# A change to a kernel

A Trainium2 kernel in raw Bass. Each change is traced through the code before it is run; then its result is given, and at the end why.

## The inputs

From the reference program:

~~~python
D_MODEL = 1024
BATCH = 1
SEQ = 128
DEPTH = 1
DEC_BATCH = 1
DEC_SEQ = 512
PAST_LEN = 128
GRID_W = 64
HEAD_DIM = 64
NA_HEADS = D_MODEL // (2 * HEAD_DIM)
DIFF_HEADS = D_MODEL // (4 * HEAD_DIM)
NA_WIDTH = NA_HEADS * HEAD_DIM
DIFF_WIDTH = DIFF_HEADS * 2 * HEAD_DIM
MIX_WIDTH = NA_WIDTH + DIFF_WIDTH
QKV_WIDTH = 3 * NA_WIDTH + 3 * DIFF_WIDTH
NA_WIN_H = 8
NA_WIN_W = 16
N_EXPERTS = 16
EC_CAPACITY_FACTOR = 2
D_FF = int(math.ceil(8 * D_MODEL / 3 / 128)) * 128
ROPE_THETA = 10000.0
Q_BLOCK = 128
NORM_EPS = 1e-5
NEG_INF = -1e30
DEEPNORM_ALPHA = (2.0 * DEPTH) ** 0.25
DEEPNORM_BETA = (8.0 * DEPTH) ** -0.25
kernel_name = "hybrid_na_diffattn_ec_moe_dit_step"
~~~

The reference program's inputs, by name, type and shape:

~~~text
x_prompt: float32 [1, 128, 1024]
x_sample: float32 [1, 512, 1024]
cache_na_k: float32 [1, 1, 8, 128, 64]
cache_na_v: float32 [1, 1, 8, 128, 64]
cache_diff_k: float32 [1, 1, 4, 2, 128, 64]
cache_diff_v: float32 [1, 1, 4, 128, 128]
c: float32 [1, 1024]
c_ctx: float32 [1024]
w_ada: float32 [1, 1024, 6144]
b_ada: float32 [1, 6144]
w_in: float32 [1, 1024, 3072]
w_out: float32 [1, 1024, 1024]
na_rel_bias: float32 [1, 8, 15, 31]
lambda_q1: float32 [1, 64]
lambda_k1: float32 [1, 64]
lambda_q2: float32 [1, 64]
lambda_k2: float32 [1, 64]
subln_g: float32 [1, 128]
ln1_g: float32 [1, 1024]
ln1_b: float32 [1, 1024]
ln2_g: float32 [1, 1024]
ln2_b: float32 [1, 1024]
w_router: float32 [1, 1024, 16]
w_gate: float32 [1, 16, 1024, 2816]
w_up: float32 [1, 16, 1024, 2816]
w_down: float32 [1, 16, 2816, 1024]
~~~

## The kernel

This version passes the check below. Parts that the changes do not touch are left out, as marked.

~~~python
import math
from contextlib import ExitStack
import numpy as np
import concourse.bass as bass
# ... lines 5 to 10 stand in the diff
D = 1024
KT = D // P
CTX = 128
LAT = 512
TOK = CTX + LAT
TT = TOK // P
GRID = 64
ROWS = LAT // GRID
HD = 64
GROUPS = 4
WIN_H, WIN_W = 8, 16
DR = 2 * WIN_H - 1
DC = 2 * WIN_W - 1
BX = DR + 1
E = 16
# ... lines 26 to 38 stand in the diff
PER_PAIR = 2 * 3 * NC_F
EXPERT_CHUNKS = E * 3 * NC_F
PAIRS = E // 2
ALPHA = 2.0 ** 0.25
# ... lines 43 to 45 left out
NEG = -1e30
PRIMED = 1
class Tally:
    def __init__(self, sem):
        self.sem, self.base, self.i, self.per, self.k = sem, 0, None, 0, 0
# ... lines 51 to 67 left out
def build(nc, a):
    ctx = ExitStack()
    with ctx:
# ... lines 71 to 87 stand in the diff
        iota1 = take(CAP_L)
        subg = take(P)
        lam_s = take(8)
        cosT = take(LAT)
# ... lines 92 to 99 left out
        rms = take(3 * 20).rearrange("p (c n) -> p c n", c=3)
        xT = take(KT * TOK).rearrange("p (k t) -> p k t", k=KT)
# ... lines 102 to 158 stand in the diff
        tokens_landed = sem("tokens_landed")
        landed = [sem(f"chunk_landed{i}") for i in range(RING)]
        chunk_used = sem("chunk_used")
# ... lines 162 to 166 left out
        def issue(eng, n):
            if n >= RING:
                eng.wait_ge(chunk_used, n - RING + 1)
            src = chunk_source(n) if n < FIRST_EXPERT_CHUNK else a["w_exp"][n - FIRST_EXPERT_CHUNK]
            eng.dma_start(ring[:, n % RING, :], src).then_inc(landed[n % RING], 16)
        def arrived(eng, n):
            eng.wait_ge(landed[n % RING], 16 * (n // RING + 1))
        def chain(ins):
            ins.then_inc(dve_own.sem, 1)
            dve_own.k += 1
            nc.vector.wait_ge(dve_own.sem, dve_own.value())
        def layer_norm(eng, x, var_sem, std_sem, t):
            for c in range(2):
                chain(eng.bn_stats(bnst[:, c, :], x[:, c * 512:(c + 1) * 512]))
            chain(eng.bn_aggr(bnag[:, 0:2], bnst))
            eng.tensor_scalar(bnag[:, 1:2], bnag[:, 1:2], EPS, None, ALU.add).then_inc(var_sem, 1)
            eng.wait_ge(std_sem, t + 1)
            chain(eng.reciprocal(bnag[:, 3:4], bnag[:, 2:3]))
            chain(eng.tensor_scalar(x, x, bnag[:, 0:1], bnag[:, 3:4], ALU.subtract, ALU.mult))
# ... lines 186 to 190 left out
        o_done = sem("o_done")
        k_stored = sem("k_stored")
# ... lines 193 to 198 stand in the diff
        tab_copied = sem("tab_copied")
        tab_stored = sem("tab_stored")
# ... lines 201 to 203 left out
        gates_stored = sem("gates_stored")
        h_done = sem("h_done")
        CK = 4
# ... lines 207 to 210 left out
        with nc.Block() as block:
            @block.sync
            def _(eng):
                for primed in (v_ready, negmax_ready, o_ready, p_ready, pt_copied, o_done, k_stored, v_stored,
                               scat_ready, scat_added):
                    eng.sem_inc(primed, PRIMED)
                for dst, name in CONSTS:
                    eng.dma_start(dst, a[name]).then_inc(const_landed, 16)
                eng.dma_start(colhot[0:DC], a["colhot"]).then_inc(const_landed, 16)
                eng.wait_ge(rpb_zero, 1)
                eng.dma_start(rpbT[0:DC, 0:2 * GROUPS * DR], a["rpbT"].rearrange("c h r -> c (h r)")).then_inc(const_landed, 16)
                eng.dma_start(lam_in, a["lambdas"].partition_broadcast(P)).then_inc(const_landed, 16)
                eng.dma_start(subg, a["subln_g"].partition_broadcast(P)).then_inc(const_landed, 16)
                for n in range(RING):
                    issue(eng, n)
                eng.dma_start(xT, a["xT"]).then_inc(tokens_landed, 16)
                for n in range(RING, ADA_CHUNKS + RING):
                    issue(eng, n)
            @block.gpsimd
            def _(eng):
                eng.memset(rpbT, 0.0).then_inc(rpb_zero, 1)
                eng.wait_ge(tab_copied, 2 * GRID // CK)
                for g in range(GROUPS):
                    eng.dma_start(bias_scratch[g], tables[:, 2 * g:2 * g + 2].rearrange("p h x c -> p (h x c)")
# ... lines 235 to 245 stand in the diff
                eng.wait_ge(const_landed, 16 * n_const)
                eng.wait_ge(wide_zero, 1)
                eng.activation(silu_w[:, :, 0:2], silu_c, ACT.Silu).then_inc(silu_done, 1)
                eng.wait_ge(mod_done, 1)
                eng.wait_ge(tokens_landed, 16)
                for k in range(0, KT, 2):
                    for v, t0, t1 in ((0, 0, CTX), (1, CTX, TOK)):
                        eng.activation(xT[:, k, t0:t1], xT[:, k, t0:t1], ACT.Identity,
                                       bias=modT[:, 0, k, v:v + 1], scale=modT[:, 1, k, v:v + 1]
                                       ).then_inc(h_done, 1)
            @block.tensor
            def _(eng):
# ... lines 258 to 268 left out
                for n in range(ADA_CHUNKS):
                    arrived(eng, n)
                    if n >= 4:
                        eng.wait_ge(ada_added, n - 3)
# ... lines 273 to 279 stand in the diff
            def _(eng):
                eng.wait_ge(const_landed, 16 * n_const)
                eng.memset(silu_w.rearrange("p k v -> p (k v)"), 0.0).then_inc(wide_zero, 1)
                chain(eng.memset(tables.rearrange("p h x c -> p (h x c)"), 0.0))
                for b in range(GRID // CK):
                    eng.wait_ge(tab_ready, b + 1)
                    for half in range(2):
                        p0 = 64 * half
                        src = ps[p0:p0 + 64, b % 4, :].rearrange("p (c n) -> p c n", c=CK)[:, :, 0:2 * GROUPS * DR]
                        dst = tables[p0:p0 + 64, :, half:half + DR, b * CK:(b + 1) * CK]
                        m = mask[p0:p0 + 64, b * CK:(b + 1) * CK].unsqueeze(1).unsqueeze(1)
                        eng.tensor_tensor(dst, src.rearrange("p c (h r) -> p h r c", r=DR),
                                          m.broadcast_to([64, 2 * GROUPS, DR, CK]), ALU.add).then_inc(tab_copied, 1)
                for m in range(2):
                    chain(eng.tensor_tensor_reduce(lam_tmp, lam_in[:, 2 * m, :], lam_in[:, 2 * m + 1, :], 1.0, 0.0,
                                                   ALU.mult, ALU.add, lam_s[:, m:m + 1]))
# ... lines 296 to 302 stand in the diff
                eng.wait_ge(ada_added, ADA_CHUNKS)
                for m in (1, 4):
                    ins = eng.tensor_scalar(modT[:, m], modT[:, m], 1.0, None, ALU.add)
# ... lines 306 to 310 left out
                for k in range(1, KT, 2):
# ... lines 312 to 317 stand in the diff
        bias_landed = sem("bias_landed")
# ... lines 319 to 331 left out
        with nc.Block() as block:
            @block.sync
            def _(eng):
# ... lines 335 to 398 left out
                    def turn(u):
                        kind, h, t, n, steps = U[u]
                        if kind == "na":
                            eng.wait_ge(p_ready, i * S_STEPS + steps[0] + 1 + PRIMED)
                        else:
                            eng.wait_ge(a_ready, i * TT + t + 1)
                        if u >= 1:
                            eng.wait_ge(pt_copied, i * NU + u + PRIMED)
                        for c in range(n // P):
                            mm = eng.transpose(ps[:, 4 + c // 4, (c % 4) * P:(c % 4 + 1) * P],
                                               Pb[:, steps[0] % 4, c * P:(c + 1) * P], ident)
                        mm.then_inc(pt_ready, 1)
# ... lines 411 to 468 left out
            def _(eng):
# ... lines 470 to 474 left out
                with eng.Fori(0, GROUPS) as i:
# ... lines 476 to 481 left out
                    for n, x in enumerate((qdf, kdf)):
# ... lines 483 to 488 left out
                        if n == 0:
                            for p0, x2 in ((0, qdfm[0]), (64, qdfm[1])):
                                eng.tensor_copy(x2[p0:p0 + 64, 0:CTX], x[p0:p0 + 64, 0:CTX])
                                ins = eng.tensor_tensor(x2[p0:p0 + 64, CTX:TOK], lat[p0:p0 + 64], tmp[p0:p0 + 64], ALU.add)
# ... lines 493 to 514 left out
                    def combine(u):
                        kind, h, t, n, steps = U[u]
                        s0, s1 = steps[0], steps[-1]
# ... lines 518 to 526 left out
                    def outputs(u):
                        kind, h, t, n, steps = U[u]
                        eng.wait_ge(o_ready, i * NU + u + 1 + PRIMED)
                        w = HD if kind == "na" else 2 * HD
                        off = 64 * h if kind == "na" else LAT
                        eng.tensor_scalar(O[:, t, bass.ds(i * P + off, w)], ps[:, 6 + u % 2, h * HD:h * HD + w], rec[:, u, 0:1],
                                          None, ALU.mult).then_inc(o_done, 1)
                    for k in range(NU + 2):
# ... lines 535 to 537 left out
                            combine(k - 1)
# ... lines 539 to 544 stand in the diff
        o_scaled = sem("o_scaled")
# ... lines 546 to 558 left out
        afft_ready = sem("afft_ready")
# ... lines 560 to 573 stand in the diff
                    issue(eng, n)
                eng.wait_ge(x1_done, TT)
                eng.dma_start(lnG, a["ln2_g"].partition_broadcast(P)).then_inc(route_landed, 16)
                eng.dma_start(lnB, a["ln2_b"].partition_broadcast(P)).then_inc(route_landed, 16)
            @block.tensor
            def _(eng):
# ... lines 580 to 613 left out
                for t in range(TT):
                    mm = eng.transpose(ps[0:E, t // 4, (t % 4) * P:(t % 4 + 1) * P], aff[:, t, :], ident)
                mm.then_inc(afft_ready, 1)
                eng.wait_ge(rank_done, 1)
# ... lines 618 to 627 stand in the diff
                eng.activation(rms[:, 1, :], rms[:, 0, :], ACT.Sqrt).then_inc(rms_rt, 1)
                for t in range(TT):
# ... lines 630 to 632 left out
                    eng.activation(OT.rearrange("p k t -> p (k t)"), ps[:, 0:2, :].rearrange("p b n -> p (b n)"),
                                   ACT.Copy).then_inc(ot_copied, 1)
                    eng.wait_ge(var_ready, t + 1)
                    eng.activation(bnag[:, 2:3], bnag[:, 1:2], ACT.Sqrt).then_inc(std_ready, 1)
                for t in range(TT):
# ... lines 638 to 641 left out
                    for k in range(KT):
                        ins = eng.activation(h2T[:, k, :], ps[:, 4 + k // 4, (k % 4) * P:(k % 4 + 1) * P], ACT.Identity,
                                             bias=modT[:, 3, k, v:v + 1], scale=modT[:, 4, k, v:v + 1])
# ... lines 645 to 652 stand in the diff
                for t in range(TT):
                    for h in range(GROUPS):
                        part = O[:, t, LAT + h * P:LAT + (h + 1) * P]
                        ins = eng.tensor_tensor_reduce(scr[:, 0:P], part, part, 1.0 / P, EPS, ALU.mult, ALU.add,
# ... lines 657 to 665 left out
                for t in range(TT):
                    for h in range(GROUPS):
                        part = O[:, t, LAT + h * P:LAT + (h + 1) * P]
                        ins = eng.scalar_tensor_tensor(out=part, in0=part, scalar=rms[:, 2, n:n + 1], in1=subg,
# ... lines 670 to 673 left out
                for t in range(TT):
# ... lines 675 to 682 left out
                    ins = eng.scalar_tensor_tensor(out=x1[:, t, :], in0=x1[:, t, :], scalar=ALPHA, in1=scr,
# ... lines 684 to 711 left out
                eng.tensor_tensor(rank[0:E], work[0:E], picked[0:E], ALU.mult).then_inc(rank_done, 1)
                eng.wait_ge(pos_ready, 1)
                chain(eng.tensor_copy(pos, ps[:, 2, 0:TT * E].rearrange("p (t e) -> p t e", t=TT)))
# ... lines 715 to 740 stand in the diff
                with eng.Fori(0, rounds) as r:
                    for m in range(RING):
                        n = first + m
                        eng.wait_ge(chunk_used, r * RING + (n - RING + 1))
                        eng.dma_start(ring[:, n % RING, :], a["w_exp"][r * RING + (n - FIRST_EXPERT_CHUNK)]
# ... lines 746 to 913 stand in the diff
    j = np.arange(P)
    rot = np.zeros((P, P), np.float32)
# ... lines 916 to 921 left out
    half = HD // 2
# ... lines 923 to 929 left out
    c0 = np.clip(w - WIN_W // 2, 0, GRID - WIN_W)
    inside = (w[None, :] >= c0[:, None]) & (w[None, :] < c0[:, None] + WIN_W)
    mask = np.where(inside, 0.0, NEG).astype(np.float32)
    x = np.arange(P)
    hot = (x[None, :] == (GRID + WIN_W - 1) - np.arange(DC)[:, None]).astype(np.float32)
    return {
# ... lines 936 to 940 left out
        "iota1": np.tile(np.arange(1, CAP_L + 1, dtype=np.float32), (P, 1)),
        "colhot": hot,
    }
def kernel(**inputs):
# ... lines 945 to 947 left out
    def rows_to_chunks(w, cols):
        return w.reshape(KT, P, -1, cols).transpose(2, 1, 0, 3)
    tokens = np.concatenate([x["x_prompt"][0], x["x_sample"][0]], axis=0)
# ... lines 951 to 961 stand in the diff
    v_df = x["cache_diff_v"][0, 0]
# ... lines 963 to 998 left out
~~~

## The check

Each version is built for the chip and then run in the instruction-level simulator with its race detector on. The run must end, and the outputs must be finite and agree with the reference within bounds. A version can fail by a data race, a semaphore race, a deadlock, NaN or inf, wrong values, a read of memory that it has not written, or a refusal by the build. The simulator fills memory that was never written with NaN and refuses most reads of bytes that still belong to an earlier tile.

## Change 1, to the kernel above

~~~diff
--- before.py
+++ after.py
@@ -5,6 +5,7 @@
 from concourse import mybir
 from concourse.alu_op_type import AluOpType as ALU
 F32 = mybir.dt.float32
+F32R = mybir.dt.float32r
 ACT = mybir.ActivationFunctionType
 AX_X = mybir.AxisListType.X
 P = 128
@@ -26,13 +27,14 @@
 CAP_L = 2 * LAT // E
 CAP_C = 2 * CTX // E
 CAP = CAP_L + CAP_C
-CAPW = 96
+STREAM = 96
+SPLIT_PRIMED = 2
 FF = 2816
 FT = FF // P
 CW = 2048
 FPC = 2
 NC_F = FT // FPC
-RING = 11
+RING = 6
 ADA_CHUNKS = 24
 OUT_CHUNKS = 4
 FIRST_EXPERT_CHUNK = ADA_CHUNKS + OUT_CHUNKS
@@ -71,17 +73,14 @@
         def sem(name):
             return ctx.enter_context(nc.semaphore(name))
         ring = ctx.enter_context(nc.sbuf_tensor("ring", [P, RING, CW], F32))
-        ARENA = 30600
-        arena = ctx.enter_context(nc.sbuf_tensor("arena", [P, ARENA], F32))
         ps = ctx.enter_context(nc.psum_tensor("ps", [P, 8, 512], F32))
         bias_scratch = nc.dram_tensor("bias_scratch", [GROUPS, P, 2 * BX * GRID], F32, kind="Internal").ap()
-        gate_scratch = nc.dram_tensor("gate_scratch", [2, KT, P], F32, kind="Internal").ap()
-        top = [0]
-        def take(n):
-            at = top[0]
-            top[0] += n
-            assert top[0] <= ARENA, top[0]
-            return arena[:, at:at + n]
+        gate_scratch = nc.dram_tensor("gate_scratch", [2, 2, KT, P], F32, kind="Internal").ap()
+        places = [ctx]
+        count = [0]
+        def take(n, dtype=F32):
+            count[0] += 1
+            return places[-1].enter_context(nc.sbuf_tensor(f"place{count[0]}", [P, n], dtype))[:, :]
         ident = take(P)
         modT = take(6 * KT * 2).rearrange("p (m k v) -> p m k v", m=6, k=KT)
         wroute = take(KT * E).rearrange("p (k e) -> p k e", k=KT)
@@ -102,57 +101,6 @@
         x1 = xT.rearrange("p k t -> p (k t)").rearrange("p (t d) -> p t d", t=TT)
         O = take(TT * D).rearrange("p (t d) -> p t d", t=TT)
         facc = O
-        rest = top[0]
-        win = take(3 * CW).rearrange("p (s k n) -> p s k n", s=3, k=KT)
-        bias = take(2 * BX * GRID).rearrange("p (h x c) -> p h x c", h=2, x=BX)
-        qna = [take(TOK) for _ in range(2)]
-        kna = take(TOK + CTX)
-        qdfm = [take(TOK) for _ in range(2)]
-        kdf = take(TOK + CTX)
-        V = take((TT + 1) * 256).rearrange("p (t n) -> p t n", t=TT + 1)
-        Pb = take(4 * 640).rearrange("p (b n) -> p b n", b=4)
-        PT = take(2 * 640).rearrange("p (b n) -> p b n", b=2)
-        qdf = PT[:, 0, :]
-        kout = take(256)
-        top[0] = rest
-        tables = take(2 * GROUPS * BX * GRID).rearrange("p (h x c) -> p h x c", h=2 * GROUPS, x=BX)
-        mask = take(GRID)
-        colhot = take(P)
-        rpbT = take(P)
-        lam_in = take(4 * HD).rearrange("p (m d) -> p m d", m=4)
-        lam_tmp = take(HD)
-        silu_w = take(KT * CAPW).rearrange("p (k v) -> p k v", k=KT)
-        top[0] = rest
-        selL = take(4 * E * CAP_L).rearrange("p (t e s) -> p t e s", t=4, e=E)
-        selC = take(E * CAP_C).rearrange("p (e s) -> p e s", e=E)
-        aff = take(TT * E).rearrange("p (t e) -> p t e", t=TT)
-        selGC = take(E * CAP_C)
-        GTc = take(2 * P).rearrange("p (a t) -> p a t", a=2)
-        lnG = take(D)
-        lnB = take(D)
-        rest2 = top[0]
-        G1 = take(2 * D).rearrange("p (v d) -> p v d", v=2)
-        OT = take(D).rearrange("p (k t) -> p k t", k=KT)
-        h2T = take(D).rearrange("p (k t) -> p k t", k=KT)
-        amax = take(TT)
-        asum = take(TT)
-        affT = take(TOK)
-        work = take(TOK)
-        picked = take(TOK)
-        rank = take(TOK)
-        zeros = take(TOK)
-        top8 = take(8)
-        pos = take(TT * E).rearrange("p (t e) -> p t e", t=TT)
-        scr = take(D)
-        top[0] = rest2
-        selG = take(4 * 2 * CAP_L).rearrange("p (t e s) -> p t e s", t=4, e=2)
-        GT = take(LAT)
-        XT = take(KT * 2 * CAPW).rearrange("p (k e s) -> p k e s", k=KT, e=2)
-        H = take(2 * FT * CAPW).rearrange("p (e f s) -> p e f s", e=2, f=FT)
-        YT = take(KT * P).rearrange("p (k s) -> p k s", k=KT)
-        YcT = take(KT * E * CAP_C).rearrange("p (k s) -> p k s", k=KT)
-        Y = take(D)
-        sg = take(2 * FPC * CAPW).rearrange("p (b f s) -> p b f s", b=2, f=FPC)
         def weights(slot):
             return ring[:, slot, :].rearrange("p (k n) -> p k n", k=KT)
         const_landed = sem("const_landed")
@@ -193,6 +141,14 @@
         v_stored = sem("v_stored")
         scat_ready = sem("scat_ready")
         scat_added = sem("scat_added")
+        places.append(ctx.enter_context(ExitStack()))
+        tables = take(2 * GROUPS * BX * GRID).rearrange("p (h x c) -> p h x c", h=2 * GROUPS, x=BX)
+        mask = take(GRID)
+        colhot = take(P)
+        rpbT = take(P)
+        lam_in = take(4 * HD).rearrange("p (m d) -> p m d", m=4)
+        lam_tmp = take(HD)
+        silu_w = take(KT * STREAM).rearrange("p (k v) -> p k v", k=KT)
         silu_done = sem("silu_done")
         mod_done = sem("mod_done")
         tab_ready = sem("tab_ready")
@@ -235,11 +191,12 @@
                                   ).then_inc(tab_stored, 16)
                 eng.wait_ge(mod_done, 1)
                 with nc.allow_non_contiguous_dma(reason="8 KiB turned from columns into rows"):
-                    for v in range(2):
-                        for k in range(KT):
-                            eng.dma_start(gate_scratch[v, k].unsqueeze(1), modT[:, 2, k, v:v + 1]
-                                          ).then_inc(gates_stored, 16)
-                eng.wait_ge(gates_stored, 16 * 2 * KT)
+                    for n, m in enumerate((2, 5)):
+                        for v in range(2):
+                            for k in range(KT):
+                                eng.dma_start(gate_scratch[n, v, k].unsqueeze(1), modT[:, m, k, v:v + 1]
+                                              ).then_inc(gates_stored, 16)
+                eng.wait_ge(gates_stored, 16 * 4 * KT)
                 eng.wait_ge(tab_stored, 16 * GROUPS)
             @block.scalar
             def _(eng):
@@ -273,7 +230,7 @@
                     w = weights(n % RING)
                     for j in range(2):
                         for k in range(KT):
-                            mm = eng.matmul(ps[:, 4 + n % 4, j * CAPW:(j + 1) * CAPW], w[:, k, j * P:(j + 1) * P],
+                            mm = eng.matmul(ps[:, 4 + n % 4, j * STREAM:(j + 1) * STREAM], w[:, k, j * P:(j + 1) * P],
                                             silu_w[:, k, :], start=(k == 0), stop=(k == KT - 1))
                     mm.then_inc(chunk_used, 1)
             @block.vector
@@ -296,7 +253,7 @@
                 flat, b_flat = modT.rearrange("p m k v -> p (m k) v"), badaT.rearrange("p m k -> p (m k)")
                 for n in range(ADA_CHUNKS):
                     eng.wait_ge(chunk_used, n + 1)
-                    src = ps[:, 4 + n % 4, 0:2 * CAPW].rearrange("p (j c) -> p j c", j=2)[:, :, 0:2]
+                    src = ps[:, 4 + n % 4, 0:2 * STREAM].rearrange("p (j c) -> p j c", j=2)[:, :, 0:2]
                     eng.tensor_tensor(flat[:, 2 * n:2 * n + 2, :], src,
                                       b_flat[:, 2 * n:2 * n + 2].unsqueeze(2).broadcast_to([P, 2, 2]), ALU.add
                                       ).then_inc(ada_added, 1)
@@ -312,6 +269,19 @@
                     for v, t0, t1 in ((0, 0, CTX), (1, CTX, TOK)):
                         eng.tensor_scalar(xT[:, k, t0:t1], xT[:, k, t0:t1], modT[:, 1, k, v:v + 1],
                                           modT[:, 0, k, v:v + 1], ALU.mult, ALU.add).then_inc(h_done, 1)
+        places.pop().close()
+        places.append(ctx.enter_context(ExitStack()))
+        win = take(3 * CW).rearrange("p (s k n) -> p s k n", s=3, k=KT)
+        bias = take(2 * BX * GRID).rearrange("p (h x c) -> p h x c", h=2, x=BX)
+        qna = [take(TOK) for _ in range(2)]
+        kna = take(TOK + CTX)
+        qdfm = [take(TOK) for _ in range(2)]
+        kdf = take(TOK + CTX)
+        V = take((TT + 1) * 256).rearrange("p (t n) -> p t n", t=TT + 1)
+        Pb = take(4 * 640).rearrange("p (b n) -> p b n", b=4)
+        PT = take(2 * 640).rearrange("p (b n) -> p b n", b=2)
+        qdf = PT[:, 0, :]
+        kout = take(256)
         U, S_STEPS = units()
         NU = len(U)
         win_landed = [sem(f"win_landed{i}") for i in range(3)]
@@ -539,6 +509,26 @@
                         if k >= 2:
                             outputs(k - 2)
                 dve_own.leave(GROUPS)
+        places.pop().close()
+        selL = take(4 * E * CAP_L).rearrange("p (t e s) -> p t e s", t=4, e=E)
+        selC = take(E * CAP_C).rearrange("p (e s) -> p e s", e=E)
+        aff = take(TT * E).rearrange("p (t e) -> p t e", t=TT)
+        lnG = take(D)
+        lnB = take(D)
+        places.append(ctx.enter_context(ExitStack()))
+        G1 = take(2 * D).rearrange("p (v d) -> p v d", v=2)
+        OT = take(D).rearrange("p (k t) -> p k t", k=KT)
+        h2T = take(D).rearrange("p (k t) -> p k t", k=KT)
+        amax = take(TT)
+        asum = take(TT)
+        affT = take(TOK)
+        work = take(TOK)
+        picked = take(TOK)
+        rank = take(TOK)
+        zeros = take(TOK)
+        top8 = take(8)
+        pos = take(TT * E).rearrange("p (t e) -> p t e", t=TT)
+        scr = take(D)
         route_landed = sem("route_landed")
         rms_sq = sem("rms_sq")
         rms_rt = sem("rms_rt")
@@ -560,14 +550,12 @@
         rank_done = sem("rank_done")
         pos_ready = sem("pos_ready")
         sel_done = sem("sel_done")
-        gtc_ready = sem("gtc_ready")
-        gtc_copied = sem("gtc_copied")
         NT = TT * GROUPS
         with nc.Block() as block:
             @block.sync
             def _(eng):
                 eng.dma_start(x1, a["x"].rearrange("t p d -> p t d")).then_inc(route_landed, 16)
-                eng.dma_start(G1, gate_scratch.rearrange("v k p -> v (k p)").partition_broadcast(P)).then_inc(route_landed, 16)
+                eng.dma_start(G1, gate_scratch[0].rearrange("v k p -> v (k p)").partition_broadcast(P)).then_inc(route_landed, 16)
                 eng.dma_start(lnG, a["ln1_g"].partition_broadcast(P)).then_inc(route_landed, 16)
                 eng.dma_start(lnB, a["ln1_b"].partition_broadcast(P)).then_inc(route_landed, 16)
                 for n in range(ADA_CHUNKS + RING, ADA_CHUNKS + RING + OUT_CHUNKS):
@@ -618,10 +606,6 @@
                 for t in range(TT):
                     mm = eng.transpose(ps[:, 2, t * E:(t + 1) * E], rank[0:E, t * P:(t + 1) * P], ident[0:E, 0:E])
                 mm.then_inc(pos_ready, 1)
-                eng.wait_ge(sel_done, 1)
-                for c in range(2):
-                    mm = eng.transpose(ps[:, 3, c * P:(c + 1) * P], selGC[:, c * P:(c + 1) * P], ident)
-                mm.then_inc(gtc_ready, 1)
             @block.scalar
             def _(eng):
                 eng.wait_ge(rms_sq, 1)
@@ -645,8 +629,6 @@
                     ins.then_inc(h2_done, 1)
                 eng.wait_ge(logit_sub, 1)
                 eng.activation(aff, aff, ACT.Exp).then_inc(aff_exp, 1)
-                eng.wait_ge(gtc_ready, 1)
-                eng.activation(GTc.rearrange("p a t -> p (a t)"), ps[:, 3, 0:256], ACT.Copy).then_inc(gtc_copied, 1)
             @block.vector
             def _(eng):
                 n = 0
@@ -715,26 +697,46 @@
                 for t in range(1, TT):
                     eng.tensor_tensor(selL[:, t - 1], pos[:, t, :].unsqueeze(2).broadcast_to([P, E, CAP_L]),
                                       iota1.unsqueeze(1).broadcast_to([P, E, CAP_L]), ALU.is_equal)
-                chain(eng.tensor_tensor(selC, pos[:, 0, :].unsqueeze(2).broadcast_to([P, E, CAP_C]),
-                                        iota1[:, 0:CAP_C].unsqueeze(1).broadcast_to([P, E, CAP_C]), ALU.is_equal))
-                eng.tensor_tensor(selGC.rearrange("p (e s) -> p e s", e=E), selC,
-                                  aff[:, 0, :].unsqueeze(2).broadcast_to([P, E, CAP_C]), ALU.mult
+                eng.tensor_tensor(selC, pos[:, 0, :].unsqueeze(2).broadcast_to([P, E, CAP_C]),
+                                  iota1[:, 0:CAP_C].unsqueeze(1).broadcast_to([P, E, CAP_C]), ALU.is_equal
                                   ).then_inc(sel_done, 1)
+        places.pop().close()
+        selG = take(TT * CAP).rearrange("p (t s) -> p t s", t=TT)
+        GT = take(TOK)
+        X = take(2 * KT * CAP).rearrange("p (e k s) -> p e k s", e=2, k=KT)
+        hid = take(2 * 256).rearrange("p (b n) -> p b n", b=2)
+        sg = take(2 * 256).rearrange("p (b n) -> p b n", b=2)
+        Y = take(D)
+        wH, wL = (take(2 * CW, F32R).rearrange("p (b n) -> p b n", b=2) for _ in range(2))
+        xH, xL = (take(2 * KT * CAP, F32R).rearrange("p (e k s) -> p e k s", e=2, k=KT) for _ in range(2))
+        hH, hL = (take(FT * CAP, F32R).rearrange("p (f s) -> p f s", f=FT) for _ in range(2))
         gather_ready = sem("gather_ready")
-        gather_done = sem("gather_done")
+        x_done = sem("x_done")
+        xh_done = sem("xh_done")
+        xsplit_done = sem("xsplit_done")
         selg_done = sem("selg_done")
         gt_ready = sem("gt_ready")
         gt_copied = sem("gt_copied")
+        wh_done = sem("wh_done")
+        piece_used = sem("piece_used")
         silu_ready = sem("silu_ready")
         h_ready = sem("h_ready")
-        yt_done = sem("yt_done")
-        y_ready = sem("y_ready")
+        ht_ready = sem("ht_ready")
+        hh_done = sem("hh_done")
+        hsplit_done = sem("hsplit_done")
         y_copied = sem("y_copied")
         acc_zero = sem("acc_zero")
-        C2 = 2 * NC_F
+        PIECES = 3 * NC_F
+        S10 = 2 * TT
+        G_BANKS = (6, 7, 3)
+        def split_count(j, m):
+            return j * PER_PAIR + (FIRST_EXPERT_CHUNK + m + 1)
+        def used_count(j, m):
+            return j * PER_PAIR + (m + 1 + SPLIT_PRIMED)
         with nc.Block() as block:
             @block.sync
             def _(eng):
+                eng.sem_inc(piece_used, SPLIT_PRIMED)
                 first = ADA_CHUNKS + OUT_CHUNKS + RING
                 rounds = (FIRST_EXPERT_CHUNK + EXPERT_CHUNKS - first) // RING
                 assert first + rounds * RING == FIRST_EXPERT_CHUNK + EXPERT_CHUNKS
@@ -746,168 +748,189 @@
                                       ).then_inc(landed[n % RING], 16)
             @block.tensor
             def _(eng):
-                eng.wait_ge(gtc_copied, 1)
+                def three(out, xh, xl, wh, wl, start, stop):
+                    eng.matmul(out, xh, wh, start=start, stop=False)
+                    eng.matmul(out, xh, wl, start=False, stop=False)
+                    return eng.matmul(out, xl, wh, start=False, stop=stop)
                 with eng.Fori(0, PAIRS) as j:
+                    eng.wait_ge(scat_added, j * 2 * S10 + PRIMED)
                     for k in range(KT):
-                        bank, c0 = k // 3, (k % 3) * 2 * CAP
+                        bank, c0 = G_BANKS[k // 3], (k % 3) * 2 * CAP
                         for t in range(1, TT):
                             eng.matmul(ps[:, bank, c0:c0 + 2 * CAP_L], x1[:, t, k * P:(k + 1) * P],
                                        selL[:, t - 1, bass.ds(j * 2, 2), :], start=(t == 1), stop=(t == TT - 1))
                         mm = eng.matmul(ps[:, bank, c0 + 2 * CAP_L:c0 + 2 * CAP], x1[:, 0, k * P:(k + 1) * P],
                                         selC[:, bass.ds(j * 2, 2), :], start=True, stop=True)
                     mm.then_inc(gather_ready, 1)
-                    eng.wait_ge(selg_done, j + 1)
-                    for t in range(4):
-                        mm = eng.transpose(ps[:, 3, t * P:(t + 1) * P], selG[:, t].rearrange("p e s -> p (e s)"), ident)
-                    mm.then_inc(gt_ready, 1)
-                    eng.wait_ge(gather_done, j * 2 * KT + 2 * KT)
+                    eng.wait_ge(x_done, j * 2 * KT + 2 * KT)
+                    eng.wait_ge(xsplit_done, j + 1)
+                    def turn(e, q):
+                        eng.wait_ge(h_ready, j * 2 * NC_F + e * NC_F + q + 1)
+                        if (e, q) >= (0, 2):
+                            eng.wait_ge(hsplit_done, j * 2 * NC_F + e * NC_F + q - 1)
+                        for f in range(FPC):
+                            mm = eng.transpose(ps[:, 2 + q % 2, f * P:f * P + CAP], hid[0:CAP, q % 2, f * P:(f + 1) * P],
+                                               ident[0:CAP, 0:CAP])
+                        mm.then_inc(ht_ready, 1)
                     for e in range(2):
-                        for c in range(NC_F):
-                            q = e * NC_F + c
-                            if q >= 2:
-                                eng.wait_ge(h_ready, j * C2 + q - 1)
-                            for w in range(2):
-                                m = e * 3 * NC_F + 2 * c + w
-                                n = FIRST_EXPERT_CHUNK + m
-                                eng.wait_ge(landed[n % RING], j * (16 * PER_PAIR // RING) + 16 * (n // RING + 1))
+                        eng.wait_ge(selg_done, j * 2 + e + 1)
+                        if e == 1:
+                            eng.wait_ge(hsplit_done, j * 2 * NC_F + NC_F)
+                        for t in range(TT):
+                            out = ps[0:CAP, 2, 0:P] if t == 0 else ps[0:CAP, 3, (t - 1) * P:t * P]
+                            mm = eng.transpose(out, selG[:, t, :], ident)
+                        mm.then_inc(gt_ready, 1)
+                        eng.wait_ge(gt_copied, j * 2 + e + 1)
+                        for p in range(PIECES):
+                            m = e * PIECES + p
+                            b = m % 2
+                            if p < 2 * NC_F:
+                                q, half = p // 2, p % 2
+                                if half == 0 and (e, q) >= (0, 2):
+                                    eng.wait_ge(h_ready, j * 2 * NC_F + e * NC_F + q - 1)
+                                eng.wait_ge(chunk_used, split_count(j, m))
+                                for k in range(KT // 2):
+                                    kk = half * (KT // 2) + k
+                                    mm = three(ps[0:CAP, q % 2, :], xH[:, e, kk, :], xL[:, e, kk, :],
+                                               wH[:, b, k * 512:(k + 1) * 512], wL[:, b, k * 512:(k + 1) * 512],
+                                               kk == 0, kk == KT - 1)
+                            else:
+                                c = p - 2 * NC_F
+                                eng.wait_ge(hsplit_done, j * 2 * NC_F + e * NC_F + c + 1)
+                                if e == 1 and c == 0:
+                                    eng.wait_ge(y_copied, j * 2 + 1)
+                                eng.wait_ge(chunk_used, split_count(j, m))
                                 for f in range(FPC):
-                                    c0 = (w * FPC + f) * CAPW
-                                    for k in range(KT):
-                                        mm = eng.matmul(ps[:, q % 2, c0:c0 + CAPW],
-                                                        weights(n % RING)[:, k, f * P:(f + 1) * P], XT[:, k, e, :],
-                                                        start=(k == 0), stop=(k == KT - 1))
-                                mm.then_inc(chunk_used, 1)
+                                    for d in range(2):
+                                        w0 = f * D + d * 512
+                                        mm = three(ps[0:CAP, 4 + d, :], hH[:, c * FPC + f, :], hL[:, c * FPC + f, :],
+                                                   wH[:, b, w0:w0 + 512], wL[:, b, w0:w0 + 512],
+                                                   c == 0 and f == 0, c == NC_F - 1 and f == FPC - 1)
+                            mm.then_inc(piece_used, 1)
+                            if p % 2 == 1 and 3 <= p <= 2 * NC_F + 1:
+                                turn(e, (p - 3) // 2)
+                        eng.wait_ge(y_copied, j * 2 + e + 1)
+                        for s in range(S10):
+                            if e or s >= 2:
+                                eng.wait_ge(scat_added, j * 2 * S10 + e * S10 + s - 1 + PRIMED)
+                            eng.matmul(ps[:, 6 + s % 2, :], GT[0:CAP, (s // 2) * P:(s // 2 + 1) * P],
+                                       Y[0:CAP, (s % 2) * 512:(s % 2 + 1) * 512], start=True, stop=True
+                                       ).then_inc(scat_ready, 1)
+            @block.scalar
+            def _(eng):
+                with eng.Fori(0, PAIRS) as j:
+                    eng.wait_ge(x_done, j * 2 * KT + 2 * KT)
+                    flat = "p e k s -> p (e k s)"
+                    eng.activation(xH.rearrange(flat), X.rearrange(flat), ACT.Copy).then_inc(xh_done, 1)
+                    for e in range(2):
+                        for p in range(PIECES):
+                            m = e * PIECES + p
+                            n = FIRST_EXPERT_CHUNK + m
+                            eng.wait_ge(landed[n % RING], j * (16 * PER_PAIR // RING) + 16 * (n // RING + 1))
+                            eng.wait_ge(piece_used, used_count(j, m - 2))
+                            eng.activation(wH[:, m % 2, :], ring[:, n % RING, :], ACT.Copy).then_inc(wh_done, 1)
+                            if p == 1:
+                                eng.wait_ge(gt_ready, j * 2 + e + 1)
+                                eng.activation(GT[0:CAP, 0:P], ps[0:CAP, 2, 0:P], ACT.Copy)
+                                eng.activation(GT[0:CAP, P:TOK], ps[0:CAP, 3, :], ACT.Copy).then_inc(gt_copied, 1)
+                            if p % 2 == 1 and 3 <= p <= 2 * NC_F + 1:
+                                q = (p - 3) // 2
+                                qq = e * NC_F + q
+                                eng.wait_ge(piece_used, used_count(j, m - 2))
+                                if qq >= 2:
+                                    eng.wait_ge(h_ready, j * 2 * NC_F + qq - 1)
+                                eng.activation(sg[0:CAP, q % 2, :], ps[0:CAP, q % 2, 0:256], ACT.Silu
+                                               ).then_inc(silu_ready, 1)
+                            if p % 2 == 1 and 5 <= p <= 2 * NC_F + 3:
+                                q = (p - 5) // 2
+                                eng.wait_ge(ht_ready, j * 2 * NC_F + e * NC_F + q + 1)
+                                src = ps[:, 2 + q % 2, 0:256].rearrange("p (f s) -> p f s", f=FPC)
+                                eng.activation(hH[:, q * FPC:(q + 1) * FPC, :], src[:, :, 0:CAP], ACT.Copy
+                                               ).then_inc(hh_done, 1)
+                        eng.wait_ge(piece_used, used_count(j, (e + 1) * PIECES - 1))
+                        eng.activation(Y[0:CAP], ps[0:CAP, 4:6, :].rearrange("p b n -> p (b n)"), ACT.Copy
+                                       ).then_inc(y_copied, 1)
+            @block.vector
+            def _(eng):
+                eng.memset(facc.rearrange("p t d -> p (t d)"), 0.0).then_inc(acc_zero, 1)
+                eng.memset(selG.rearrange("p t s -> p (t s)"), 0.0).then_inc(acc_zero, 1)
+                eng.wait_ge(acc_zero, 2)
+                with eng.Fori(0, PAIRS) as j:
+                    def scatter_matrix(e):
                         if e == 1:
-                            eng.wait_ge(yt_done, j * 8 + 4)
-                        for c in range(NC_F):
-                            q = e * NC_F + c
-                            m = e * 3 * NC_F + 2 * NC_F + c
-                            n = FIRST_EXPERT_CHUNK + m
-                            eng.wait_ge(h_ready, j * C2 + q + 1)
-                            eng.wait_ge(landed[n % RING], j * (16 * PER_PAIR // RING) + 16 * (n // RING + 1))
-                            wd = ring[:, n % RING, :].rearrange("p (f d) -> p f d", f=FPC)
-                            for f in range(FPC):
-                                ft = c * FPC + f
-                                for k in range(KT):
-                                    mm = eng.matmul(ps[:, 4 + k // 4, (k % 4) * CAPW:(k % 4 + 1) * CAPW],
-                                                    wd[:, f, k * P:(k + 1) * P], H[:, e, ft, :],
-                                                    start=(ft == 0 and k % 4 == 0), stop=(ft == FT - 1),
-                                                    skip_group_check=True)
-                            mm.then_inc(chunk_used, 1)
-                    eng.wait_ge(yt_done, j * 8 + 8)
-                    eng.wait_ge(scat_added, j * 8 + PRIMED)
-                    for k in range(KT):
-                        mm = eng.transpose(ps[:, 6 + k // 4, (k % 4) * P:(k % 4 + 1) * P], YT[:, k, :], ident)
-                    mm.then_inc(y_ready, 1)
-                    eng.wait_ge(y_copied, j + 1)
-                    eng.wait_ge(gt_copied, j + 1)
-                    for s in range(8):
-                        if s >= 2:
-                            eng.wait_ge(scat_added, j * 8 + s - 1 + PRIMED)
-                        eng.matmul(ps[:, 6 + s % 2, :], GT[:, (s // 2) * P:(s // 2 + 1) * P],
-                                   Y[:, (s % 2) * 512:(s % 2 + 1) * 512], start=True, stop=True
-                                   ).then_inc(scat_ready, 1)
-            @block.scalar
-            def _(eng):
-                with eng.Fori(0, PAIRS) as j:
-                    eng.wait_ge(gt_ready, j + 1)
-                    eng.wait_ge(scat_ready, j * 8 + PRIMED)
-                    eng.activation(GT, ps[:, 3, :], ACT.Copy).then_inc(gt_copied, 1)
-                    for q in range(C2):
-                        e, c = q // NC_F, q % NC_F
-                        eng.wait_ge(chunk_used, j * PER_PAIR + ADA_CHUNKS + OUT_CHUNKS + e * 3 * NC_F + 2 * c + 2)
-                        if q >= 2:
-                            eng.wait_ge(h_ready, j * C2 + q - 1)
-                        eng.activation(sg[:, q % 2].rearrange("p f s -> p (f s)"), ps[:, q % 2, 0:FPC * CAPW], ACT.Silu
-                                       ).then_inc(silu_ready, 1)
-                    eng.wait_ge(y_ready, j + 1)
-                    eng.activation(Y, ps[:, 6:8, :].rearrange("p b n -> p (b n)"), ACT.Copy).then_inc(y_copied, 1)
-            @block.vector
-            def _(eng):
-                chain(eng.memset(XT.rearrange("p k e s -> p (k e s)"), 0.0))
-                eng.memset(facc.rearrange("p t d -> p (t d)"), 0.0).then_inc(acc_zero, 1)
-                eng.wait_ge(acc_zero, 1)
-                with eng.Fori(0, PAIRS) as j:
-                    eng.tensor_tensor(selG, selL[:, :, bass.ds(j * 2, 2), :],
-                                      aff[:, 1:TT, bass.ds(j * 2, 2)].unsqueeze(3).broadcast_to([P, 4, 2, CAP_L]),
-                                      ALU.mult).then_inc(selg_done, 1)
+                            eng.wait_ge(gt_ready, j * 2 + 1)
+                        ea = j * 2 + e
+                        eng.tensor_tensor(selG[:, 0, CAP_L:CAP].unsqueeze(1), selC[:, bass.ds(ea, 1), :],
+                                          aff[:, 0, bass.ds(ea, 1)].unsqueeze(2).broadcast_to([P, 1, CAP_C]), ALU.mult)
+                        eng.tensor_tensor(selG[:, 1:TT, 0:CAP_L].unsqueeze(2), selL[:, :, bass.ds(ea, 1), :],
+                                          aff[:, 1:TT, bass.ds(ea, 1)].unsqueeze(3).broadcast_to([P, 4, 1, CAP_L]),
+                                          ALU.mult).then_inc(selg_done, 1)
+                    scatter_matrix(0)
                     eng.wait_ge(gather_ready, j + 1)
                     for k in range(KT):
-                        bank, c0 = k // 3, (k % 3) * 2 * CAP
+                        bank, c0 = G_BANKS[k // 3], (k % 3) * 2 * CAP
                         for v, b0, n, s0 in ((1, c0, CAP_L, 0), (0, c0 + 2 * CAP_L, CAP_C, CAP_L)):
                             src = ps[:, bank, b0:b0 + 2 * n].rearrange("p (e s) -> p e s", e=2)
-                            eng.tensor_scalar(XT[:, k, :, s0:s0 + n], src, modT[:, 4, k, v:v + 1],
-                                              modT[:, 3, k, v:v + 1], ALU.mult, ALU.add).then_inc(gather_done, 1)
+                            eng.tensor_scalar(X[:, :, k, s0:s0 + n], src, modT[:, 4, k, v:v + 1],
+                                              modT[:, 3, k, v:v + 1], ALU.mult, ALU.add).then_inc(x_done, 1)
+                    eng.wait_ge(xh_done, j + 1)
+                    eng.tensor_tensor(xL, X, xH.bitcast(F32), ALU.subtract).then_inc(xsplit_done, 1)
                     for e in range(2):
-                        for c in range(NC_F):
-                            q = e * NC_F + c
-                            eng.wait_ge(silu_ready, j * C2 + q + 1)
-                            eng.tensor_tensor(H[:, e, c * FPC:(c + 1) * FPC, :], sg[:, q % 2],
-                                              ps[:, q % 2, FPC * CAPW:2 * FPC * CAPW].rearrange("p (f s) -> p f s", f=FPC),
-                                              ALU.mult).then_inc(h_ready, 1)
-                        eng.wait_ge(chunk_used, j * PER_PAIR + ADA_CHUNKS + OUT_CHUNKS + (e + 1) * 3 * NC_F)
-                        for b in range(2):
-                            src = ps[:, 4 + b, 0:4 * CAPW].rearrange("p (k s) -> p k s", k=4)
-                            g = modT[:, 5, 4 * b:4 * b + 4, :]
-                            eng.tensor_tensor(YT[:, 4 * b:4 * b + 4, e * CAP_L:(e + 1) * CAP_L], src[:, :, 0:CAP_L],
-                                              g[:, :, 1:2].broadcast_to([P, 4, CAP_L]), ALU.mult).then_inc(yt_done, 1)
-                            eng.tensor_tensor(YcT[:, 4 * b:4 * b + 4, bass.ds(j * 2 * CAP_C + e * CAP_C, CAP_C)],
-                                              src[:, :, CAP_L:CAP], g[:, :, 0:1].broadcast_to([P, 4, CAP_C]),
-                                              ALU.mult).then_inc(yt_done, 1)
-                    for s in range(8):
-                        eng.wait_ge(scat_ready, j * 8 + s + 1 + PRIMED)
-                        dst = facc[:, 1 + s // 2, (s % 2) * 512:(s % 2 + 1) * 512]
-                        eng.tensor_tensor(dst, ps[:, 6 + s % 2, :], dst, ALU.add).then_inc(scat_added, 1)
-        yc_ready = sem("yc_ready")
-        yc_copied = sem("yc_copied")
-        cscat_ready = sem("cscat_ready")
-        cacc_done = sem("cacc_done")
+                        for p in range(PIECES):
+                            m = e * PIECES + p
+                            n = FIRST_EXPERT_CHUNK + m
+                            eng.wait_ge(wh_done, j * PER_PAIR + m + 1)
+                            eng.tensor_tensor(wL[:, m % 2, :], ring[:, n % RING, :], wH[:, m % 2, :].bitcast(F32),
+                                              ALU.subtract).then_inc(chunk_used, 1)
+                            if e == 0 and p == 4:
+                                scatter_matrix(1)
+                            if p % 2 == 1 and 3 <= p <= 2 * NC_F + 1:
+                                q = (p - 3) // 2
+                                eng.wait_ge(silu_ready, j * 2 * NC_F + e * NC_F + q + 1)
+                                if (e, q) >= (0, 2):
+                                    eng.wait_ge(ht_ready, j * 2 * NC_F + e * NC_F + q - 1)
+                                eng.tensor_tensor(hid[0:CAP, q % 2, :], sg[0:CAP, q % 2, :],
+                                                  ps[0:CAP, q % 2, 256:512], ALU.mult).then_inc(h_ready, 1)
+                            if p % 2 == 1 and 5 <= p <= 2 * NC_F + 3:
+                                q = (p - 5) // 2
+                                eng.wait_ge(hh_done, j * 2 * NC_F + e * NC_F + q + 1)
+                                src = ps[:, 2 + q % 2, 0:256].rearrange("p (f s) -> p f s", f=FPC)
+                                eng.tensor_tensor(hL[:, q * FPC:(q + 1) * FPC, :], src[:, :, 0:CAP],
+                                                  hH[:, q * FPC:(q + 1) * FPC, :].bitcast(F32), ALU.subtract
+                                                  ).then_inc(hsplit_done, 1)
+                        for s in range(S10):
+                            eng.wait_ge(scat_ready, j * 2 * S10 + e * S10 + s + 1 + PRIMED)
+                            dst = facc[:, s // 2, (s % 2) * 512:(s % 2 + 1) * 512]
+                            eng.tensor_tensor(dst, ps[:, 6 + s % 2, :], dst, ALU.add).then_inc(scat_added, 1)
         var2_ready = sem("var2_ready")
         std2_ready = sem("std2_ready")
         y_done = sem("y_done")
         stored = sem("stored")
+        g2_landed = sem("g2_landed")
+        G2 = selL.rearrange("p t e s -> p (t e s)")[:, 0:2 * D].rearrange("p (v d) -> p v d", v=2)
         with nc.Block() as block:
             @block.sync
             def _(eng):
-                for n, t in enumerate((1, 2, 3, 4, 0)):
-                    eng.wait_ge(y_done, n + 1)
+                eng.dma_start(G2, gate_scratch[1].rearrange("v k p -> v (k p)").partition_broadcast(P)
+                              ).then_inc(g2_landed, 16)
+                for t in range(TT):
+                    eng.wait_ge(y_done, t + 1)
                     eng.dma_start(a["y"][t], x1[:, t, :]).then_inc(stored, 16)
                 eng.wait_ge(stored, 16 * TT)
-            @block.tensor
-            def _(eng):
-                for c in range(2):
-                    if c:
-                        eng.wait_ge(yc_copied, 1)
-                    for k in range(KT):
-                        mm = eng.transpose(ps[:, k // 4, (k % 4) * P:(k % 4 + 1) * P], YcT[:, k, c * P:(c + 1) * P], ident)
-                    mm.then_inc(yc_ready, 1)
-                    eng.wait_ge(yc_copied, c + 1)
-                    for s in range(2):
-                        mm = eng.matmul(ps[:, 2 + s, :], GTc[:, c, :], Y[:, s * 512:(s + 1) * 512],
-                                        start=(c == 0), stop=(c == 1))
-                    mm.then_inc(cscat_ready, 1)
             @block.scalar
             def _(eng):
-                for c in range(2):
-                    eng.wait_ge(yc_ready, c + 1)
-                    if c:
-                        eng.wait_ge(cscat_ready, 1)
-                    eng.activation(Y, ps[:, 0:2, :].rearrange("p b n -> p (b n)"), ACT.Copy).then_inc(yc_copied, 1)
                 for t in range(TT):
                     eng.wait_ge(var2_ready, t + 1)
                     eng.activation(bnag[:, 2:3], bnag[:, 1:2], ACT.Sqrt).then_inc(std2_ready, 1)
             @block.vector
             def _(eng):
                 eng.wait_ge(route_landed, 16 * 6)
-                for n, t in enumerate((1, 2, 3, 4, 0)):
-                    x = x1[:, t, :]
-                    if t == 0:
-                        eng.wait_ge(cscat_ready, 2)
-                        mix = ps[:, 2:4, :].rearrange("p b n -> p (b n)")
-                    else:
-                        mix = facc[:, t, :]
-                    chain(eng.scalar_tensor_tensor(out=x, in0=x, scalar=ALPHA, in1=mix, op0=ALU.mult, op1=ALU.add))
-                    layer_norm(eng, x, var2_ready, std2_ready, n)
+                eng.wait_ge(g2_landed, 16)
+                for t in range(TT):
+                    x, f = x1[:, t, :], facc[:, t, :]
+                    chain(eng.tensor_tensor(f, f, G2[:, min(t, 1), :], ALU.mult))
+                    chain(eng.scalar_tensor_tensor(out=x, in0=x, scalar=ALPHA, in1=f, op0=ALU.mult, op1=ALU.add))
+                    layer_norm(eng, x, var2_ready, std2_ready, t)
                     chain(eng.tensor_tensor(x, x, lnG, ALU.mult))
                     eng.tensor_tensor(x, x, lnB, ALU.add).then_inc(y_done, 1)
 def constants():
@@ -951,11 +974,11 @@
     w_in = x["w_in"][0].reshape(KT, P, 6, GROUPS, P)
     w_in = np.stack([w_in[:, :, [0, 1]], w_in[:, :, [3, 4]], w_in[:, :, [2, 5]]], axis=0)
     w_in = w_in.transpose(4, 0, 2, 1, 3, 5).reshape(GROUPS, 3, P, KT, 256)
-    gate = x["w_gate"][0].reshape(E, KT, P, NC_F, 256).transpose(0, 3, 2, 1, 4).reshape(E, NC_F, 1, P, CW)
-    up = x["w_up"][0].reshape(E, KT, P, NC_F, 256).transpose(0, 3, 2, 1, 4).reshape(E, NC_F, 1, P, CW)
+    gate_up = np.stack([x["w_gate"][0].reshape(E, 2, KT // 2, P, NC_F, 256),
+                        x["w_up"][0].reshape(E, 2, KT // 2, P, NC_F, 256)], axis=0)
+    gate_up = gate_up.transpose(1, 5, 2, 4, 3, 0, 6).reshape(E, 2 * NC_F, P, CW)
     down = x["w_down"][0].reshape(E, NC_F, FPC, P, D).transpose(0, 1, 3, 2, 4).reshape(E, NC_F, P, CW)
-    gu = np.concatenate([gate, up], axis=2).reshape(E, 2 * NC_F, P, CW)
-    w_exp = np.concatenate([gu, down], axis=1).reshape(EXPERT_CHUNKS, P, CW)
+    w_exp = np.concatenate([gate_up, down], axis=1).reshape(EXPERT_CHUNKS, P, CW)
     k_na = x["cache_na_k"][0, 0].reshape(GROUPS, 2, CTX, HD).transpose(0, 1, 3, 2).reshape(GROUPS, P, CTX)
     k_df = x["cache_diff_k"][0, 0].transpose(0, 1, 3, 2).reshape(GROUPS, P, CTX)
     v_na = x["cache_na_v"][0, 0].reshape(GROUPS, 2, CTX, HD).transpose(0, 2, 1, 3).reshape(GROUPS, CTX, P)
~~~

### Trace

1. Hunks in diff order.
- Names: `F32R` is added, `CAPW` becomes `STREAM`, `SPLIT_PRIMED = 2` is new, and `RING` goes 11 → 6.
- SBUF: the arena gives way to one tensor per `take`, held in nested ExitStacks. `gate_scratch` gains a leading 2.
- Block 1: 32 gate DMAs; `STREAM` slices.
- Block 2 tiles, then block 3 tiles; the `selGC`/`GTc` transposes and `gtc_*` go; `G1` reads `gate_scratch[0]`.
- Expert block: rewritten. Weights move, and tokens are stationary. There are high/low F32R splits on scalar and vector, and new banks 6, 7, 3 (gather), 0/1 (gate and up), 2/3 (transposes), 4/5 (down), 6/7 (scatter).
- Last block: the prompt scatter goes, and `G2` is loaded over `selL`.
- Host: the gate/up packing changes.

2. Space. The ring is 6·2048 = 12288 floats. The old bound `top[0] <= ARENA` with the old expert phase (6992 + 11264 = 18256) caps the persistent part at 30600 − 18256 = 12344. The new expert phase keeps `selL` 4096, `selC` 256, `aff` 80, `lnG` and `lnB` 2048 = 6480. It adds 400 + 640 + 1280 + 512 + 512 + 1024 + 8192 + 2560 + 3520 = 18640. The total is at most 49752 floats, 199008 bytes, against about 208 KiB usable by the Trainium skill's SBUF page. The attention phase adds only 17920. It fits. The stacks close in LIFO order: each temporary stack is popped before later tensors enter `ctx`.

3. Ring arithmetic at 6. Block 1 issues chunks 0 to 29; chunk 29 waits `chunk_used` ≥ 24, the last ada chunk. Block 3 issues 30 to 33, waiting for 25 to 28, the four output chunks, all already loaded in block 1. The expert block has first = 34 and rounds = 522/6 = 87, so the assert gives 34 + 522 = 556 = 28 + 528. A pair has 66 pieces, a multiple of 6, so slots repeat per pair; 16·66/6 = 176 per slot. Piece m=0 is chunk 28, slot 4, wait 80: chunks 4, 10, 16, 22, 28 give five landings. Correct.

4. Who frees a ring slot? In the expert block sync waits on `chunk_used`, now incremented by vector's `wL` subtraction. That op waits `wh_done`, so scalar's read of the slot precedes it. Vector itself never waits `landed`, but scalar does before `wh_done`. Both readers are ordered.

5. `piece_used` is primed by sync inside the same block where tensor increments it. Can a wait be met by the wrong increment? At j=0, m=0 scalar waits `used_count(0,-2)` = 1; tensor's first increment needs `split_count(0,0)` = 29, hence vector's first split, hence scalar's `wH` after that wait. Only the prime can meet it, and it adds 2 at once, so m=1 (wait 2) is also met by it. m=2 waits 3, the prime plus piece 0. At j=1, m=0 waits 67: 65 pieces used, through piece 64, the previous user of buffer 0. Ordered.

6. `wH` and `wL` reuse. Scalar's wait for piece m−2 covers tensor's reads; vector's read of `wH` for m−2 precedes `chunk_used`, which tensor waited for before that piece. Vector's `wL` write waits `wh_done` for m, so it inherits the same order. Closed.

7. Gather. Tensor waits `scat_added` ≥ 20j+1, meaning all 20j adds are done, which frees banks 6 and 7. Bank 3 was last read by hsplit q=9; tensor waited for all hsplits before down piece c=10. Each bank holds at most 3·160 = 480 columns. `X` gets slots 0–63 and 64–79, so all 80 are written; x_done rises 16 per pair. `xL` waits `xh_done`, which scalar gives after x_done, covering vector's own write-then-read of `X`. At pair j+1 `xH` is rewritten only after `gather_ready`, issued after every earlier matmul; the Trainium skill's TensorE page says matmuls complete in program order.

8. Scatter matrix. The memset zeroes all of `selG`, with `acc_zero` ≥ 2 awaited; later writes touch only `[0, 64:80]` and `[1:5, 0:64]`, so the cross zeros stay. For e=1 vector waits `gt_ready` 2j+1 at p=4. For e=0 of the next pair, the last `scat_ready` wait follows the transposes. `GT` for e=1 is written after `gt_ready` 2j+2, which follows the e=0 scatter matmuls.

9. Gate/up trip, q=0, e=0. Pieces 0 and 1 fill bank 0, with start at kk=0 and stop at kk=7. Scalar at p=3 waits piece 1 used, then Silu; vector at p=3 makes `hid[0]`; tensor after piece 3 runs `turn(e, 0)`. Scalar at p=5 copies `hH`; vector at p=5 writes `hL`. Nobody waits on a later step: tensor's p=3 needs split 3, which both engines make before their q=0 work. In the middle, q=5: tensor's piece 10 waits h_ready 4, covering index 3, the last user of bank 1; `turn` q=5 waits hsplit 4, index 3, the last user of bank 3. At the end `turn` q=10 comes after p=23, already a down piece (c=1) needing only hsplit 1; hsplit(10) is at vector p=25, and c=10 is p=32. No cycle.

10. Parity at e=1, q=0. Gate/up bank 0 was used by q=10, yet `h_ready` 22j+10 covers only index 9. Does index 10 escape? Tensor already waited `hsplit_done` 22j+11, after h(10). `sg[0]`: scalar waited `ht_ready` for q=10, after `h_ready`. `hid[0]`: vector waited `hh_done` for q=10, after the transpose. All closed transitively.

11. Down and Y. Banks 4/5 start once at c=0, f=0. Scalar copies after piece 32 or 65. Tensor waits `y_copied` before scattering. Before e=1's pieces, tensor waits `gt_copied`; scalar needs pieces 31 and 32 only, both used. The chunks for m=33, 34 need chunks 27 and 28 of that pair split, already done. No deadlock. Scatter step G waits `scat_added` ≥ G, meaning adds through G−2: the right bank. An add 10 steps later reads `facc` after its predecessor through that same wait.

12. Bank collisions: scalar and vector read `ps[:, q%2]` in sequence (silu_ready) while tensor writes the other bank; `hH` and `hL` reads of bank 2+q%2 are chained by hh_done. None overlap.

13. Operand legality. F32R operands are both sides of each `three`, written by an ACT copy or a subtract into F32R tensors, so they are produced in that type. Outputs are fp32 `[80, 512]`, one bank. Each vector op has at most one PSUM input, and all start at partition 0. The transposes use `ident[0:80, 0:80]` with 80 input rows. How the builder treats F32R beyond this, the Trainium skill does not say.

14. Removed waits. Tensor used to start with `gtc_copied`, which followed `sel_done`; now `selL` and `selC` reach tensor only across the block boundary. Is that enough? Block 3's sync opens with `eng.dma_start(x1, ...)` over `xT` with no wait in its block, and vector opens by reading `O` from block 2. The boundary therefore must order other engines' finished work, as far as the printed lines show; the code of Block is not printed. `G2` over `selL` comes behind the same boundary.

15. Values. Host transpose (1,5,2,4,3,0,6) gives E, chunk, half, P, k, gate/up, 256, matching the `k * 512` slices with gate in 0:256. `hid` is silu(gate)·up. Gate m=5 moves to the end: `G2[:, min(t, 1)]` picks v=0 for the prompt tile. 32 DMAs give 512 = `16 * 4 * KT`. The three products drop only low×low, so accuracy stays close to fp32.

16. Weighing. No fault was found. The riskiest new access is scalar's overwrite of `wH`, closed by `eng.wait_ge(piece_used, used_count(j, m - 2))`. Residual doubt lies in the same-block prime, the F32R build rules and the block boundary. The forecast is a pass.

Verdict before the run: it passes the check (chance of passing: 80 in 100).

### Result

The version passed the check.

## Why change 1 passed

A near version failed with a data race:

~~~text
PsumBankConflict: PSUM bank conflict (core 0): PE WRITE(ps) and the earlier DVE READ(ps) both use PSUM bank 2, partitions 0-31, and nothing orders them: the earlier instruction is DVE instruction #672 and engine PE is only synchronized with DVE instructions through #671.
Prior Instruction I-4936 : DVE TensorTensor wait:S[hh_done]>=R[DVE_tmp_4892] out=[dt.float32r@place67_set:[[1760, 128], [1, 160]]] in=[dt.float32@ps_set+1024:[[4096, 128], [128, 2], [1, 80]], dt.float32@place66_set:[[1760, 128], [1, 160]]] op=AluOpType.subtract  update:S[hsplit_done]++1
[cut]
~~~

From that version to this one:

~~~diff
--- before.py
+++ after.py
@@ -770,6 +770,5 @@
                             eng.wait_ge(hsplit_done, j * 2 * NC_F + e * NC_F + q - 1)
                         for f in range(FPC):
-                            c0 = (q % 2) * 256 + f * P
-                            mm = eng.transpose(ps[:, 2, c0:c0 + CAP], hid[0:CAP, q % 2, f * P:(f + 1) * P],
+                            mm = eng.transpose(ps[:, 2 + q % 2, f * P:f * P + CAP], hid[0:CAP, q % 2, f * P:(f + 1) * P],
                                                ident[0:CAP, 0:CAP])
                         mm.then_inc(ht_ready, 1)
@@ -846,5 +845,5 @@
                                 q = (p - 5) // 2
                                 eng.wait_ge(ht_ready, j * 2 * NC_F + e * NC_F + q + 1)
-                                src = ps[:, 2, (q % 2) * 256:(q % 2 + 1) * 256].rearrange("p (f s) -> p f s", f=FPC)
+                                src = ps[:, 2 + q % 2, 0:256].rearrange("p (f s) -> p f s", f=FPC)
                                 eng.activation(hH[:, q * FPC:(q + 1) * FPC, :], src[:, :, 0:CAP], ACT.Copy
                                                ).then_inc(hh_done, 1)
@@ -896,5 +895,5 @@
                                 q = (p - 5) // 2
                                 eng.wait_ge(hh_done, j * 2 * NC_F + e * NC_F + q + 1)
-                                src = ps[:, 2, (q % 2) * 256:(q % 2 + 1) * 256].rearrange("p (f s) -> p f s", f=FPC)
+                                src = ps[:, 2 + q % 2, 0:256].rearrange("p (f s) -> p f s", f=FPC)
                                 eng.tensor_tensor(hL[:, q * FPC:(q + 1) * FPC, :], src[:, :, 0:CAP],
                                                   hH[:, q * FPC:(q + 1) * FPC, :].bitcast(F32), ALU.subtract
~~~

The place most easily broken is the hidden-tile transpose. Tensor transposes chunk q while vector may still be reading chunk q−1 for `hL`. `turn` waits `hsplit_done` only up to chunk q−2, and not at all for q below 2 of expert 0. It is kept right by `ps[:, 2 + q % 2, f * P:f * P + CAP]`: neighbouring chunks use banks 2 and 3, so the q−2 wait covers the bank being written.

The near version put both chunks in bank 2, at columns `(q % 2) * 256`. Its message names the vector subtract reading bank 2 (`ps_set+1024`) after `hh_done`, unordered with a PE write. The read starts at the bank's first column and fills the first 160 `hL` values, so it is q=0 of an expert; the PE write is likely the q=1 transpose. Vector issues `hid` for q=1 just before `hL` for q=0, which fits PE being synchronized through #671 and not #672.

The deciding rule is in the Trainium skill's PSUM page and the message: two engines on one bank and quadrant collide even in disjoint columns.

At expert 1, q=0 reuses bank 2 after q=10; `eng.wait_ge(hsplit_done, j * 2 * NC_F + NC_F)` covers it.

The trace in hindsight. The forecast was right. Step 9 decided it: "`turn` q=5 waits hsplit 4, index 3, the last user of bank 3" is exactly the bank alternation that the near version lacked; for banks 2 and 3 step 12 names only the reads.

Step 9 also says "c=1) needing only hsplit 1"; the wait ends in `c + 1`, so at j=0, e=0 the count is 2. Chunk 1 is split at vector's p=7, so no cycle follows. Step 13 says "The transposes use `ident[0:80, 0:80]` with 80 input rows", which holds only for `hid`: the `selG` transposes take the whole `ident` and 128 rows, which the build also accepted.

Step 16 names the `wH` overwrite as riskiest, while the near run broke at bank 2.

Steps 13 and 14 left doubts on F32R and on the unprinted Block; the pass settles both for the build and simulator, and with them the prime in step 5. A chip run is not run.

To carry over. When a double-buffered PSUM tile is guarded by a wait that trails two steps, check that its two halves lie in different banks, because disjoint columns of one bank still collide between tensor and vector.
